# A change to a kernel

A Trainium2 kernel in raw Bass. Each change is traced through the code before it is run; then its result is given, and at the end why.

## The inputs

From the reference program:

~~~python
D_MODEL = 1024
BATCH = 1
SEQ = 256
DEPTH = 2
MEM_LEN = 256
HEAD_DIM = 64
LRU_WIDTH = 256
LRU_BLOCKS = 4
LRU_BLOCK = LRU_WIDTH // LRU_BLOCKS
CONV_WIDTH = 4
LRU_C = 8.0
FOX_HEADS = 8
FOX_WIDTH = FOX_HEADS * HEAD_DIM
RET_HEADS = 4
RET_WIDTH = RET_HEADS * HEAD_DIM
MIX_WIDTH = LRU_WIDTH + FOX_WIDTH + RET_WIDTH
SPLIT_SIZES = (LRU_WIDTH, LRU_WIDTH, FOX_WIDTH, FOX_WIDTH, FOX_WIDTH, FOX_HEADS, RET_WIDTH, RET_WIDTH, RET_WIDTH, RET_WIDTH)
IN_WIDTH = sum(SPLIT_SIZES)
CROSS_HEADS = 4
CROSS_HEAD_DIM = D_MODEL // CROSS_HEADS
D_FF = ((8 * D_MODEL + 3 * 256 - 1) // (3 * 256)) * 256
Q_BLOCK = 128
RET_CHUNK = 128
ROPE_THETA = 10000.0
EPS = 1e-6
DEPTH_2 = 1
D_MIX = D_MODEL
N_HEADS = 8
N_KV_HEADS = 2
D_ATTN = N_HEADS * HEAD_DIM
D_KV = N_KV_HEADS * HEAD_DIM
WINDOW = 128
BLOCK = 128
D_GMLP = D_MIX - D_ATTN
CHUNK = 128
N_GMLP_GROUPS = 8
GMLP_GROUP_DIM = D_GMLP // N_GMLP_GROUPS
D_IN = D_ATTN + 2 * D_KV + 2 * D_GMLP
N_EXPERTS = 16
CAPACITY_FACTOR = 2
def setup_inputs(seed=0):
    out = dict(first_inputs(seed))
    for name, value in second_inputs(seed + 1).items():
        if name != "x":
            out[name + "_2"] = value
    return out
def setup_inputs(seed=0):
    import zlib
    import numpy as np
    out = dict(_drawn_inputs(seed))
    spreads = {}
    factors = {'b_rg': 8.0,
     'b_ig': 8.0,
     'post_ffn_g': 3.208,
     'b_ada_2': 6.329,
     'norm_pre_mix_2': 3.564,
     'norm_post_mix_2': 4.075,
     'sink_2': 64.0,
     'sgu_ln_g_2': 21.609,
     'sgu_ln_b_2': 200.0,
     'b_s_2': 5.673,
     'norm_out_attn_2': 5.071,
     'norm_out_gmlp_2': 5.338,
     'norm_post_ffn_2': 4.462}
    for name, (base, spread) in spreads.items():
        noise = np.random.default_rng([zlib.crc32(name.encode()), seed]).standard_normal(out[name].shape)
        drawn = base * np.exp(spread * noise) if base else spread * noise
        out[name] = __import__('jax').numpy.asarray(drawn.astype(out[name].dtype))
    for name, factor in factors.items():
        out[name] = (out[name] * factor).astype(out[name].dtype)
    return out
~~~

## The kernel

This version passes the check below. Parts that the changes do not touch are left out, as marked.

~~~python
from contextlib import ExitStack
import math
import numpy as np
import concourse.bass as bass
from concourse import mybir
F32 = mybir.dt.float32
I32 = mybir.dt.int32
F32R = mybir.dt.float32r
ALU = mybir.AluOpType
ACT = mybir.ActivationFunctionType
AX = mybir.AxisListType
EPS = 1e-6
# ... lines 13 to 35 left out
        own = np.where(diff >= 0, np.exp(gamma[h] * np.maximum(diff, 0)), 0.0) / 8
# ... lines 37 to 47 left out
BIG = 5632
class Signals:
    def __init__(self, nc, ctx):
        self.nc, self.ctx, self.sems, self.count, self.value, self.first = nc, ctx, {}, {}, {}, True
    def sem(self, family):
        if family not in self.sems:
            self.sems[family] = self.ctx.enter_context(self.nc.semaphore("s_" + family))
        return self.sems[family]
    def up(self, family, *key, by=1):
        n = self.count[family] = self.count.get(family, 0) + by
        assert ((family, *key) not in self.value) if self.first else self.value[(family, *key)] == (family, n), (family, key)
        self.value[(family, *key)] = (family, n)
        return self.sem(family), by
    def step(self, family):
        self.count[family] = self.count.get(family, 0) + 1
        return self.sem(family), 1
    def now(self, family):
        return self.sem(family), self.count[family]
    def same(self, new, old):
        self.value[new] = self.value[old]
    def at(self, *name):
        family, n = self.value.get(name, (name[0], 1)) if self.first else self.value[name]
        return self.sem(family), n
# ... lines 71 to 75 left out
class Banks:
    def __init__(self):
        self.uses, self.reset = {}, None
        self.begin()
    def begin(self):
        self.next, self.held, self.n = 0, {}, [0] * 8
    def take(self, name, hold):
        i = self.next % 4
        while i in self.held.values():
            i = (i + 1) % 4
        self.next = i + 1
# ... lines 87 to 91 left out
    def give(self, name, i):
        self.n[i] += 1
        self.uses[name] = (i, self.n[i])
        return i, self.n[i]
# ... lines 96 to 107 left out
FILL = {("mix", 0): (("k", 0), ("k", 1), ("k", 2), ("k", 3)), ("post_mix", 0): (("v", 0), ("v", 1), ("v", 2), ("v", 3)),
# ... lines 109 to 115 left out
    def step(self, n=1):
        for _ in range(n):
            for jobs in self.lanes:
                if jobs:
                    try:
                        next(jobs[0])
                    except StopIteration:
                        jobs.pop(0)
# ... lines 124 to 128 left out
def place(c):
# ... lines 130 to 134 left out
def two(ap):
    return ap.rearrange("p (a b) -> p a b", a=2)
def part(pair, *ix):
    return [x[ix] for x in pair]
def memory(nc, ctx):
    M = Memory()
    def sb(name, shape, dt=F32, at=ctx):
        return at.enter_context(nc.sbuf_tensor(name, shape, dt))
    M.PS = ctx.enter_context(nc.psum_tensor("PS", [128, 8, 512], F32))
# ... lines 144 to 146 left out
    M.SEL = sb("SEL", [128, 2, 512], F32R)
    sb("above", [128, 1024])
    C1, N1 = CN1[:, 0:NCONST + 4096], CN1[:, NCONST + 4096:NCONST + 8192]
    M.CST, M.AD = C1[:, 0:NCONST], [C1[:, NCONST + 256 * i:NCONST + 256 + 256 * i] for i in range(2)]
    J1 = C1[:, NCONST + 512:NCONST + 512 + 3584]
    M.ID = M.CST[:, 0:128]
    M.XN, M.GA = (N1[:, 2048 * i:2048 * i + 2048].rearrange("p (a b) -> p a b", a=2) for i in range(2))
    M.PP = [J1[:, 512 * i:512 + 512 * i] for i in range(3)]
    M.PQ = [J1[:, 1536 + 512 * i:2048 + 512 * i] for i in range(2)]
    M.JK = J1[:, 2560:3584]
    M.DG, M.D2, M.D3 = (M.JK[:, 256 * i:256 * i + 256] for i in range(1, 4))
    M.TEMP = [M.JK[:, 256 * i:256 * i + 256] for i in range(4)]
    M.SQ = M.JK[:, 256:768]
    M.PT = sb("PT", [128, PC["n"]])
    M.X = sb("X", [128, 2, 1024])
    M.WR = sb("WR", [128, 8, 16])
    M.T = sb("T", [128, 288])
    M.CSN = sb("CSN", [128, 4, 32])
    M.WF = sb("WF", [128, 8, 8])
    M.ONE = sb("ONE", [128, 8], F32R)
    M.FH, M.FL = (sb(n, [128, 64], F32R)[:, 0:64].rearrange("p (a b) -> p a b", a=8) for n in ("FH", "FL"))
    with ExitStack() as first:
        M.S = sb("S", [128, 10240], F32, first)
        M.BD = sb("BD", [128, 4, 128], F32, first)
        M.MEM = [sb(n, [128, 8, 256], F32R, first) for n in ("MEMh", "MEMl")]
        M.HT = [sb(n, [128, 8, 256], F32R, first) for n in ("HTh", "HTl")]
        M.W = sb("W", [128, 2048 * NW], F32, first)
        M.SLOT = [M.W[:, 2048 * i:2048 * i + 2048] for i in range(NW)]
        M.SLOT = M.SLOT[-1:] + M.SLOT[:-1]
        M.WH = [sb(f"WH{i}", [128, 2048], F32R, first) for i in (1, 0)][::-1]
        M.WL = [sb(f"WL{i}", [128, 2048], F32R, first) for i in range(2)]
        M.MX = [sb(n, [128, 8, 256], F32R, first) for n in ("MXh", "MXl")]
    M.XS = sb("XS", [128, 8, 512])
    M.XP = [sb(f"XP{i}", [128, 2, 1024], F32R) for i in range(2)]
# ... lines 181 to 183 left out
    M.WRG, M.FOLD, M.LC, M.LP = BD[:, 0:144], BD[:, 144:160], M.WF[:, :, :].rearrange("p a b -> p (a b)")[:, 0:16], M.DG
    M.HF = N1[:, 0:2048].rearrange("p (a b) -> p a b", a=8)
    M.YA = N1[:, 0:2048].rearrange("p (a b) -> p a b", a=2)
    M.W1 = N1[:, 2048:3072].rearrange("p (a b) -> p a b", a=4)
    M.PLACE = [(11008 + BIG * i, 11008 + BIG * i + BIG) for i in range(5)]
    M.PLACE.insert(1, None)
    M.BIG = [WB[:, BIG * i:BIG * i + BIG] for i in range(5)]
    M.BIG.insert(1, C1[:, 320:320 + BIG])
    M.HALVES = [CN1[:, 320 + BIG:320 + BIG + BIG // 2], HALF[:, :]]
# ... lines 193 to 197 left out
    M.GB = view(9216, 1024)
    M.XN1, M.XE = view(7168, 2, 1024), view(2048, 2, 1024)
    M.QT, M.KT, M.V = view(0, 4, 256), view(1024, 4, 256), view(2048, 2, 512)
    M.XC, M.LY = view(3072, 2, 256), view(3584, 2, 256)
    M.A1, M.A2, M.A3, M.A4 = (view(4096 + 512 * i, 2, 256) for i in range(4))
    M.LX = view(5120, 2, 259)
    M.RQ, M.RK, M.RV, M.RG = (view(6144 + 512 * i, 2, 256) for i in range(4))
    M.QR, M.KR, M.S1 = view(8192, 2, 256), view(8704, 2, 256), view(9216, 2, 256)
# ... lines 206 to 214 stand in the diff
    M.AK = view(2048, 8, 128)
    M.AS = [M.AK[:, :, 32 * i:32 * i + 32] for i in range(4)]
    M.AW = [view(3072 + 2048 * i, 8, 256) for i in range(2)]
    M.K2, M.V2 = view(1024, 2, 256), view(1536, 2, 128)
    M.VG, M.UG = view(1792, 2, 512), view(2816, 2, 512)
    M.G1, M.G2 = view(3840, 2, 512), view(4864, 2, 512)
    M.WS, M.LN = view(5888, 8, 128), view(6912, 2, 512)
    M.AT, M.GM = view(7936, 2, 512), view(8960, 2, 512)
    M.HD = [view(4096 + 704 * i, 704) for i in range(2)]
    M.HH = [view(5504 + 704 * i, 22, 32) for i in range(2)]
    M.SG = [view(6912 + 256 * i, 256) for i in range(2)]
    M.R4 = view(7424, 2, 128)
    M.DN = [view(8192 + 1024 * i, 2, 512) for i in range(2)]
    M.small, at = {}, 0
# ... lines 229 to 233 left out
        M.small[name] = M.T[:, at:at + n]
        at += n
    return M
def tensor_program(e, C):
    up, at, same, M = C.sig.up, C.sig.at, C.sig.same, C.M
    PS, HT, MX, MEM, X, S = M.PS, M.HT, M.MX, M.MEM, M.X, M.S
# ... lines 240 to 247 left out
    def free(*use):
        return C.free(use)
# ... lines 250 to 257 left out
    def unit(name, l, kind, n, off=0):
        m = C.units.add(name, l, kind, n, off)
        i = m % 2
        e.wait_ge(*at("low", m))
        a = 8 if kind == "cols" else 2
        return m, [x[i][:, :].rearrange("p (a b) -> p a b", a=a) for x in (M.WH, M.WL)]
    def proj_t(name, l, n, src, to, off=0, norm=None):
        m, u = unit(name, l, "cols", n, off)
# ... lines 266 to 273 stand in the diff
                ins.then_inc(*up("unit", m))
# ... lines 275 to 277 left out
    def proj_r(name, l, n, src, to, off=0):
        m, u = unit(name, l, "cols", n, off)
        ps = two(take(to, hold=True))
# ... lines 281 to 289 left out
    def y_unit(name, l, n, src, y, of=None, start=False, last=False):
# ... lines 291 to 309 left out
    def turning(name, srcs, chunks):
        for k0 in range(0, chunks, 2):
            ps = two(take(("turn", name, k0)))
            for k in range(2):
                for t in range(2):
                    o, i = ps[:, k, 128 * t:128 * t + 128], srcs[t][:, 128 * (k0 + k):128 * (k0 + k) + 128]
                    ins = e.transpose(o, i, M.ID)
            ins.then_inc(*up("full", "turn", name, k0))
            yield
    def norming(name, rows=M.XN1, pad=0):
        for _ in range(1 + pad):
            yield
        e.wait_ge(*at("scaled_first", name, 1))
        e.wait_ge(*at("scaled_second", name, 1))
        yield from turning(name, [rows[:, 0, :], rows[:, 1, :]], 8)
    def busy(name, n):
        use = ("busy", *name)
        ps = take(use)
        for _ in range(n):
            ins = mm(ps[:, 0:256], M.ID, M.CST[:, 0:256], True, True)
        ins.then_inc(*C.freed(*use))
    def turn_tile(name, t):
        e.wait_ge(*at("scaled_first", name, t))
        for k0 in range(0, 8, 2):
            use, ps = ("turn", name, k0), two(PS[:, k0 // 2, :])
            if k0 == 4:
                e.wait_ge(*at("scaled_second", name, t))
            if t == 0:
                C.banks.give(use, 4 + k0 // 2)
            for k in range(k0, k0 + 2):
                ins = e.transpose(ps[:, k - k0, 128 * t:128 * t + 128], M.XN1[:, t, 128 * k:128 * k + 128], M.ID)
            if t:
                ins.then_inc(*up("full", *use))
    def pre_norm(name, pad=0):
        for _ in range(pad):
            yield
        turn_tile(name, 0)
        yield
        turn_tile(name, 1)
    def run_all(job):
        for _ in job:
            pass
# ... lines 352 to 355 left out
            proj_r("w_cv", l, n, MEM, ("v", l, n))
# ... lines 357 to 363 stand in the diff
            fill(layer, *u)
        nrm = pre_norm(name, int(len(units) == 1))
        beside.add(nrm)
        fill(layer, *units[-1])
        beside.finish(nrm)
# ... lines 369 to 374 left out
        ps, acc, ones = take(("ada", n)), products(i, M), M.CST[:, C_ONES:C_ONES + 128]
# ... lines 376 to 525 left out
        for w, src in (("tq", M.RQ), ("tk", M.RK)):
# ... lines 527 to 555 left out
    def cross(l):
# ... lines 557 to 609 left out
    def ffn(l):
# ... lines 611 to 629 left out
    for l in range(2):
        mixer(l)
        norm_after(("post_mix", l), ("cross", l), l)
        cross(l)
        norm_after(("post_cross", l), ("ffn", l), 1)
        ffn(l)
# ... lines 636 to 642 stand in the diff
            m, u = unit("w_in_2", 0, "cols", 2)
            ps = take(("kv2",))
            for k in range(8):
                mm3(ps[:, 0:256], part(u, slice(None), k, slice(0, 128)), part(HT, slice(None), k), k == 0, k == 7)
# ... lines 647 to 718 left out
        ps = take(("lc",))
# ... lines 720 to 727 left out
        for _ in turning(("gm",), [M.GM[:, 0, :], M.GM[:, 1, :]], 4):
# ... lines 729 to 736 left out
        for _ in turning(("at",), [M.AT[:, 0, :], M.AT[:, 1, :]], 4):
# ... lines 738 to 753 left out
        ps = take(("lgp", t))
# ... lines 755 to 766 left out
    ps = take(("lg",))
    for t in range(2):
        e.wait_ge(*free("lgp", t))
        ins = mm(ps[:, 16 * t:16 * t + 16], M.LP[:, 128 * t:128 * t + 128], M.FOLD, True, True)
# ... lines 771 to 773 left out
    ps = take(("aff_t",))
    e.wait_ge(*at("aff"))
    for t in range(2):
        ins = e.transpose(ps[0:16, 128 * t:128 * t + 128], aff[:, 16 * t:16 * t + 16], M.ID)
    ins.then_inc(*up("full", "aff_t"))
    busy(("exp", 3), 12)
    ps = take(("pos_t",))
    e.wait_ge(*at("pos"))
    for t in range(2):
        ins = e.transpose(ps[:, 16 * t:16 * t + 16], M.W1[0:16, 3, 128 * t:128 * t + 128], M.ID[0:16, 0:16])
# ... lines 784 to 786 left out
        ps = take((name, k))[:, a:b]
# ... lines 788 to 794 left out
    C.loads = 0
# ... lines 796 to 819 left out
        ps = spare(("sg", ex))
# ... lines 821 to 933 left out
def scalar_program(e, C):
    up, at, M, K = C.sig.up, C.sig.at, C.M, C.M.small
    PS, HT, MX, MEM, X = M.PS, M.HT, M.MX, M.MEM, M.X
    beside = Beside()
    step, now, free, freed = C.sig.step, C.sig.now, C.free, C.freed
    units = C.units.all
    done = set()
    here = 0
    def par(name, i=0, n=1):
        a = PC[name][0] + i
        return M.PT[:, a:a + n]
# ... lines 945 to 958 left out
    def unit(between=None, *args):
        nonlocal here
        ahead()
        here += 1
        if between:
            between(*args)
        beside.step(2)
    def full(*use):
        e.wait_ge(*at("full", *use))
        i, _ = C.banks.uses[use]
        return PS[:, (4 + i) % 8, :]
    def squares(name, src, ready, tiles=(0, 1)):
        for t in tiles:
            for h in range(2):
                e.wait_ge(*at(*ready, t, h))
                e.activation(M.XN1[:, t, 512 * h:512 * h + 512], src[:, t, 512 * h:512 * h + 512], ACT.Square, scale=1.0 / 32,
                             accum_out=K["ss4"][:, 2 * t + h:2 * t + h + 1]).then_inc(*up("sq", name, t, h))
    def scaled(name, src=X, dst=M.XN1):
        for t in range(2):
            e.wait_ge(*at("rstd", name, t))
            e.activation(dst[:, t, 512:1024], src[:, t, 512:1024], ACT.Copy, scale=K["rs"][:, t:t + 1]).then_inc(
                *up("scaled_second", name, t))
    def turning(name, dst, first, chunks, gain):
        for k0 in range(0, chunks, 2):
            ps = two(full("turn", name, k0))
            for k in (k0, k0 + 1):
                g = 1.0 if gain is None else gain[:, k:k + 1]
                e.activation(dst[0][:, first + k, :], ps[:, k - k0, :], ACT.Identity, scale=g).then_inc(*up("hi", name, k))
            yield
    def norming(name, gain, ready, src=X, dst=HT, rows=M.XN1, pad=0):
        squares(name, src, ready)
        yield
        scaled(name, src, rows)
        for _ in range(pad if pad else 1):
            yield
        yield from turning(name, dst, 0, 8, gain)
    def run_all(job):
        for _ in job:
            pass
    def post_squares(y, src=None):
# ... lines 999 to 1011 left out
    def norm_after(place, nrm, layer):
        units = FILL[place]
        if len(units) == 1:
            early()
            next(nrm)
        for n, u in enumerate(units[:-1]):
            unit()
            if n == (len(units) > 2):
                next(nrm)
            fill_out(layer, *u)
        if not units:
            next(nrm)
# ... lines 1024 to 1031 stand in the diff
            e.activation(K["sp2"][:, 2 * l:2 * l + 2], par(f"lam{l}", 0, 2), ACT.Abs).then_inc(*step("act_step"))
        e.wait_ge(*now("act_step"))
        e.activation(K["sp2"], K["sp2"], ACT.Exp, scale=-1.0).then_inc(*up("sp_exp"))
# ... lines 1035 to 1039 left out
        e.activation(K["cs"], par("c", 0, 8), ACT.Tanh, scale=0.5).then_inc(*up("c_tanh"))
        yield
# ... lines 1042 to 1050 stand in the diff
            e.wait_ge(*at("wf", l))
            e.activation(M.FH, M.WF[:, :, :], ACT.Copy).then_inc(*up("forget_high", l))
            yield
            e.wait_ge(*free("fz", l))
            e.activation(ZF[1], ZF[0], ACT.Abs).then_inc(*step("act_step"))
            e.wait_ge(*now("act_step"))
            e.activation(ZF[1], ZF[1], ACT.Exp, scale=-1.0).then_inc(*up("f_exp", l))
# ... lines 1058 to 1070 stand in the diff
            t1, t2 = flat(M.A1), flat(M.A2)
            e.activation(t1, flat(M.LY), ACT.Square).then_inc(*up("ly_sq", l))
            yield
            e.wait_ge(*at("ly_poly", l))
            e.activation(t2, t1, ACT.Tanh, scale=float(np.sqrt(2 / np.pi))).then_inc(*up("ly_tanh", l))
# ... lines 1076 to 1152 left out
        unit(heads, 1)
        k_out(1)
# ... lines 1155 to 1160 stand in the diff
        unit(heads, 5)
        e.activation(M.RV, two(full("rv", l)), ACT.Copy).then_inc(*freed("rv", l))
        unit(heads, 6)
        ps = two(full("rg", l))
        e.wait_ge(*at("rot", l, 0, 1))
        e.activation(M.S1, ps, ACT.Tanh, scale=0.5).then_inc(*up("rg_tanh", l))
# ... lines 1167 to 1187 left out
    def cross(l):
# ... lines 1189 to 1226 left out
    def ffn(l):
        for n in range(11):
# ... lines 1229 to 1244 left out
            e.activation(MX[0][:, 2 * i:2 * i + 2, :], A, ACT.Copy).then_inc(*up("f_hi", l, n))
# ... lines 1246 to 1248 left out
    e.activation(K["warm"], K["zero"], ACT.Square).then_inc(*step("act_step"))
    squares(("mix", 0), X, ("x",))
    scaled(("mix", 0))
    high(0)
    here = 0
    e.wait_ge(*at("par"))
    run_all(turning(("mix", 0), HT, 0, 8, par("pre_mix0", 0, 8)))
    early()
    for l in range(2):
        mixer(l)
        post_squares(("mix", l))
        norm_after(("post_mix", l), norming(("cross", l), par(f"pre_cross{l}", 0, 8), ("x", "mix", l)), l)
        cross(l)
        post_squares(("cross", l))
        norm_after(("post_cross", l), norming(("ffn", l), par(f"pre_ffn{l}", 0, 8), ("x", "cross", l)), 1)
        ffn(l)
        post_squares(("ffn", l))
        if l == 0:
            norm_after(("post_ffn", 0), norming(("mix", 1), par("pre_mix1", 0, 8), ("x", "ffn", 0)), 1)
    def second():
        nonlocal here
        squares(("mix2",), X, ("x", "ffn", 1))
        scaled(("mix2",))
        for k0 in (0, 4):
            ps = two(full("turn", ("mix2",), k0 + 2))
            for k in (k0 + 2, k0 + 3):
                if k >= 4:
                    e.wait_ge(*at("biased_low", k - 4))
# ... lines 1277 to 1283 stand in the diff
        def scores(h):
# ... lines 1285 to 1298 left out
        def step(i, between=None, *args):
            if 2 <= i < 10:
                turned(i - 2)
            if between:
                between(*args)
            if i < 8:
                scores(i)
# ... lines 1306 to 1308 left out
        def gelu_square(name, n):
            y, t1, _ = gelu_views(name, n)
# ... lines 1311 to 1315 left out
        def gelu_tanh(name, n):
            _, t1, t2 = gelu_views(name, n)
# ... lines 1318 to 1322 left out
        ps = full("kv2")
# ... lines 1324 to 1369 left out
        ins = e.activation(o, o, ACT.Exp, bias=K["amx"][:, t:t + 1], accum_out=K["asm"][:, t:t + 1])
    ins.then_inc(*up("aexp"))
    def xs_out(k, name="xs", a=0, b=512):
        e.activation(M.XS[:, k, a:b], full(name, k)[:, a:b], ACT.Identity, scale=K["gs"][:, 8 + k:9 + k],
                     bias=K["MT"][:, 16 + k:17 + k]).then_inc(*freed(name, k))
# ... lines 1375 to 1379 left out
        ps = full("sg", ex)
# ... lines 1381 to 1392 left out
def vector_program(e, C):
    up, at, M, K = C.sig.up, C.sig.at, C.M, C.M.small
    PS, HT, MX, MEM, X = M.PS, M.HT, M.MX, M.MEM, M.X
    beside = Beside()
    now, free, freed, same = C.sig.now, C.free, C.freed, C.sig.same
    units = C.units.all
    done = set()
    here = 0
    def par(name, i=0, n=1):
        a = PC[name][0] + i
        return M.PT[:, a:a + n]
    def step():
        return C.sig.step("dve_step")
    def own():
        e.wait_ge(*now("dve_step"))
    def ts(o, i, s1, s2, o1, o2=None):
        return e.tensor_scalar(o, i, s1, None, o1) if o2 is None else e.tensor_scalar(o, i, s1, s2, o1, o2)
    def stt(o, a, s, b, o1, o2):
        return e.scalar_tensor_tensor(out=o, in0=a, scalar=s, in1=b, op0=o1, op1=o2)
# ... lines 1412 to 1417 left out
    def low_half(m, p):
        i, c = m % 2, slice(1024 * p, 1024 * p + 1024)
        e.wait_ge(*at("high", m))
        e.tensor_tensor(M.WL[i][:, c], M.SLOT[m % NW][:, c], M.WH[i][:, c].bitcast(F32),
                        ALU.subtract).then_inc(*(up("low", m) if p else up("low", m, "half")))
        done.add(m)
# ... lines 1424 to 1427 left out
    def early():
        m = here + 1
        if m < len(units) and m not in done:
            low(m)
    def last_unit():
# ... lines 1433 to 1438 stand in the diff
        here += 1
        if between:
            between(*args)
        beside.step(2)
    def full(*use):
        e.wait_ge(*at("full", *use))
        i, _ = C.banks.uses[use]
        return PS[:, (4 + i) % 8, :]
    def mean_square(name, ready, t, out):
# ... lines 1448 to 1458 stand in the diff
            e.wait_ge(*at("hi", name, k0 + 1))
            for k in (k0, k0 + 1):
                g = 1.0 if gain is None else gain[:, k:k + 1]
                ins = stt(dst[1][:, first + k, :], ps[:, k - k0, :], g, dst[0][:, first + k, :].bitcast(F32), ALU.mult, ALU.subtract)
            ins.then_inc(*freed("turn", name, k0))
            yield
    def norming(name, gain, dst=HT, *rows, pad=0):
        norm_head(name, *rows)
# ... lines 1467 to 1472 stand in the diff
    def post_norm(y, gain, src=None, tmp=M.TMP, between=None, before_sum=None):
        for t in range(2):
            if t and between:
                between()
# ... lines 1477 to 1508 left out
    def ada_sum(i):
# ... lines 1510 to 1513 left out
        i, _ = C.banks.uses[("ada", n)]
        ps, sec, j = PS[:, 4 + i, :], n // 4, n % 4
# ... lines 1516 to 1520 left out
        if sec < 2:
            s = 8 * sec + 2 * j
            o, b, i = K["MT"][:, s:s + 2], par("b_ada", s, 2), ps[:, 0:2]
# ... lines 1524 to 1536 stand in the diff
            return
        for n in range(len(units) - 1):
            unit()
            if n == (len(units) > 2):
                next(nrm)
        beside.add(nrm)
        unit()
        beside.finish(nrm)
    def parameters():
# ... lines 1546 to 1569 left out
        stt(K["cs"], K["cs"], 1.0, par("c", 0, 8), ALU.add, ALU.mult).then_inc(*step())
        own()
        ts(K["cs"], K["cs"], 0.5, None, ALU.mult).then_inc(*up("cs"))
# ... lines 1573 to 1580 stand in the diff
        ins.then_inc(*step())
        own()
        turn = 2 * np.pi
# ... lines 1584 to 1589 left out
        for s in range(2):
            r = M.REST[:, s]
            ts(n_, p_, float(1 / turn), 0.25 * (1 - s), ALU.mult, ALU.add).then_inc(*step())
            own()
# ... lines 1594 to 1601 stand in the diff
            own()
            stt(r, n_, -c3, r, ALU.mult, ALU.add).then_inc(*step())
            own()
# ... lines 1605 to 1610 stand in the diff
        def forget():
            e.wait_ge(*at("forget_high", l))
            e.tensor_tensor(M.FL, M.WF[:, :, :], M.FH.bitcast(F32), ALU.subtract).then_inc(*up("forget_split", l))
# ... lines 1614 to 1627 left out
            ts(ZF[2], ZF[2], -1.0, None, ALU.add).then_inc(*step())
            own()
            e.tensor_tensor(ZF[2], ZF[1], ZF[2], ALU.subtract).then_inc(*step())
            own()
            e.tensor_tensor(ZF[3], ZF[3], ZF[2], ALU.add).then_inc(*step())
            own()
# ... lines 1634 to 1641 stand in the diff
        def recurrence():
            e.wait_ge(*free("lx", l))
            for c in range(2):
                o = M.XC[:, c, :]
                w = [par(f"conv_w{l}", 2 * j + c) for j in range(4)]
                ts(o, M.LX[:, c, 3:259], w[3], par(f"conv_b{l}", c), ALU.mult, ALU.add).then_inc(*step())
# ... lines 1648 to 1689 left out
        ps = two(full("lx", l))
# ... lines 1691 to 1699 left out
        for _ in range(3):
# ... lines 1701 to 1750 left out
        def retained():
            i, _ = C.banks.uses[("ry", l)]
# ... lines 1753 to 1770 left out
            stt(flat(M.A3), flat(M.A3), 0.5, flat(M.RG), ALU.mult, ALU.mult).then_inc(*up("gated", l))
# ... lines 1772 to 1779 stand in the diff
        if l == 0:
            beside.finish(memory)
        heads(7)
        for w, dst in (("tq", M.QR), ("tk", M.KR)):
# ... lines 1784 to 1799 left out
        for _ in FILL[("mix", l)][2:]:
# ... lines 1801 to 1803 left out
    def cross(l):
# ... lines 1805 to 1841 left out
    def ffn(l):
        for n in range(11):
# ... lines 1844 to 1862 left out
            e.tensor_tensor(MX[1][:, 2 * i:2 * i + 2, :], A, MX[0][:, 2 * i:2 * i + 2, :].bitcast(F32), ALU.subtract).then_inc(
# ... lines 1864 to 1866 left out
        if l:
# ... lines 1868 to 1874 stand in the diff
    for i in range(2):
        ins = e.tensor_copy(M.ONE[64 * i:64 * i + 64, :], M.ID[0:64, 0:8])
    ins.then_inc(*up("one_hot"))
    e.wait_ge(*at("par"))
    run_all(nrm)
    for l in range(2):
# ... lines 1881 to 1912 stand in the diff
        def scores(h):
# ... lines 1914 to 1917 left out
            stt(P, M.CST[:, C_DIST:C_DIST + 512], float(2.0 ** -(h + 1)), PS[:, h % 2, :], ALU.mult, ALU.add).then_inc(*up("sc_out", "second", h))
# ... lines 1919 to 1939 left out
        def head_step(i):
            if i < 8:
                scores(i)
            if 1 <= i < 9:
                factors(i - 1)
            if i >= 4 and i % 2 == 0:
                values(i - 4)
                values(i - 3)
# ... lines 1948 to 1950 left out
        def gelu_poly(name, n):
            y, t1, _ = gelu_views(name, n)
# ... lines 1953 to 1956 left out
        def gelu_out(name, n):
            y, _, t2 = gelu_views(name, n)
# ... lines 1959 to 1979 left out
        e.wait_ge(*at("gb", "mix2"))
        e.tensor_tensor(M.GA[:, 0, :], M.GA[:, 0, :], M.GB, ALU.mult).then_inc(*up("ga_mix"))
        ps = full("kv2")
        for j in range(2):
            for h in range(2):
                ins = e.tensor_copy(M.K2[64 * h:64 * h + 64, j, :], ps[64 * j:64 * j + 64, 0:256])
# ... lines 1986 to 2009 stand in the diff
        head_step(9)
        def spatial(t):
            ps = full("sgu", t)
            e.tensor_tensor(M.GM[:, t, :].rearrange("p (g c) -> p g c", g=8), ps.rearrange("p (g c) -> p g c", g=8),
                            par("b_s", 0, 8).unsqueeze(2).broadcast_to([128, 8, 64]), ALU.add).then_inc(*freed("sgu", t))
# ... lines 2015 to 2074 left out
        ins = stt(aff[:, c], lg[:, c], K["rs"][:, t:t + 1], M.LC, ALU.mult, ALU.add)
# ... lines 2076 to 2085 left out
        ins = ts(K["aff"][:, 16 * t:16 * t + 16], K["aff"][:, 16 * t:16 * t + 16], K["asm"][:, t:t + 1], None, ALU.mult)
# ... lines 2087 to 2091 left out
    for i in range(4):
        src = wk if i else at_
# ... lines 2094 to 2120 left out
    for ex in range(16):
# ... lines 2122 to 2133 left out
        for hf in range(2):
# ... lines 2135 to 2137 left out
            for t in range(2 if ex < 15 else 0):
                o = M.YA[:, t, 512 * hf:512 * hf + 512]
                e.wait_ge(*at("full", "scat", ex, hf, t))
                i, _ = C.banks.uses[("scat", ex, hf, t)]
# ... lines 2142 to 2149 left out
def gpsimd_program(e, C):
# ... lines 2151 to 2158 left out
    def post_rstd(y):
        for t in range(2):
            e.wait_ge(*at("pms", *y, t))
            power(K["rs2"][:, t:t + 1], K["ms"][:, t:t + 1], 1).then_inc(*up("prs", *y, t))
    def gain(row, *to):
        e.dma_start(M.GB, row.broadcast_to([128, 1024])).then_inc(*up("gb", *to, by=16))
    e.memset(K["mhalf"], -0.5)
    e.memset(K["zero"], 0.0)
    e.memset(flat(M.BD[:, :, :]), 0.0).then_inc(*up("set"))
# ... lines 2168 to 2174 stand in the diff
                for h in range(2):
                    key = (l,) if (g, c, h) == (1, 1, 1) else (l, g, c, h)
# ... lines 2177 to 2248 left out
def sync_program(e, C, out):
    up, at, same, M, K, D = C.sig.up, C.sig.at, C.sig.same, C.M, C.M.small, C.D
    units = C.units.all
    def load_unit(m):
        name, l, kind, n, off = units[m]
        w, a = D[name][l], 8
        src = w[:, 256 * n + off:256 * n + off + 256] if kind == "cols" else w[256 * n:256 * n + 256, :]
# ... lines 2256 to 2291 left out
    def buffer():
# ... lines 2293 to 2298 left out
        else:
            lo, hi = M.PLACE[i]
# ... lines 2301 to 2312 left out
    for ex in range(16):
        for wname in ("w_gate_2", "w_up_2", "w_down_2"):
            w = D[wname][0, ex].rearrange("(p r) d -> p (r d)", p=128)
            for i in range(4):
                if c == EXTRA:
# ... lines 2318 to 2320 left out
                    for h in range(2):
                        lo = BIG * i + BIG // 2 * h
# ... lines 2323 to 2325 left out
                if c == EXTRA + 1:
                    lo = BIG * i
# ... lines 2328 to 2335 left out
                if (ex, wname, i) == (15, "w_down_2", 3):
                    for j, piece in enumerate(PIECES):
                        lo, hi = 512 * piece[0], 512 * piece[-1] + 512
# ... lines 2339 to 2347 left out
class Shared:
# ... lines 2349 to 2351 left out
    def free(self, *use):
        use = use[0] if len(use) == 1 and isinstance(use[0], tuple) else use
        i, k = self.banks.uses[use]
        return self.sig.sem(f"bank{i}"), k
    def freed(self, *use):
        i, _ = self.banks.uses[use]
        return self.sig.sem(f"bank{i}"), 1
def program(nc, D, out):
    with ExitStack() as ctx:
# ... lines 2361 to 2370 left out
        def _(e):
            tensor_program(e, C)
        @block.scalar
        def _(e):
            scalar_program(e, C)
        @block.vector
        def _(e):
            vector_program(e, C)
        @block.gpsimd
        def _(e):
            gpsimd_program(e, C)
        @block.sync
        def _(e):
# ... lines 2384 to 2388 left out
def layout(inputs):
    g = {k: np.ascontiguousarray(inputs[k]) for k in _DIRECT}
    def rows(a):
# ... lines 2392 to 2422 left out
~~~

## The check

Each version is built for the chip and then run in the instruction-level simulator with its race detector on. The run must end, and the outputs must be finite and agree with the reference within bounds. A version can fail by a data race, a semaphore race, a deadlock, NaN or inf, wrong values, a read of memory that it has not written, or a refusal by the build. The simulator fills memory that was never written with NaN and refuses most reads of bytes that still belong to an earlier tile. The race detector takes semaphore waits and drains, with what follows from them, as order. Queue order serves between TensorE's matmuls and transposes, except in the row-tile case below; on another engine it does not order a compute instruction's write after an earlier compute instruction's read, whatever the distance. It also counts as data races, when nothing orders them, two engines on one PSUM bank and 32-partition quadrant, reads included; two matmuls from different row tiles of one tiling mode into one bank and quadrant; and two Pool instructions in which different Q7 cores both read or both write the same 16 partitions, the cores being counted from each operand's start partition. A wait on an engine's compute instruction covers its earlier compute instructions. Most reads of SBUF or PSUM bytes last written under another tensor's name are refused, padding included.

## Change 1, to the kernel above

~~~diff
--- before.py
+++ after.py
@@ -206,9 +206,9 @@
     M.R1, M.R2 = (v.rearrange("p (t h f) -> p t h f", t=2, h=4) for v in (M.DG, M.D2))
     M.ZF = [v[0:8, :] for v in (M.DG, M.D2, M.D3, M.JK[:, 0:256])]
     M.CN = M.MX[0][0:72, 6, :]
-    M.ANG = M.S[:, 9216:9280].rearrange("p (t f) -> p t f", t=2)
-    M.TURNS = M.S[:, 9280:9344].rearrange("p (t f) -> p t f", t=2)
-    M.REST = M.S[:, 9344:9472].rearrange("p (s t f) -> p s t f", s=2, t=2)
+    M.ANG = M.S[:, 9728:9792].rearrange("p (t f) -> p t f", t=2)
+    M.TURNS = M.S[:, 9792:9856].rearrange("p (t f) -> p t f", t=2)
+    M.REST = M.S[:, 9856:9984].rearrange("p (s t f) -> p s t f", s=2, t=2)
     M.CQ, M.TMP = view(0, 8, 256), view(0, 2, 1024)
     M.CV, M.CK = M.XN, N1[:, 2048:4096].rearrange("p (a b) -> p a b", a=8)
     M.A = [view(512 * i, 2, 256) for i in range(2)]
@@ -266,8 +266,8 @@
         ps = two(take(to, hold=True))
         for j in range(2):
             for k in range(8):
-                if norm and j == 0 and k % 2 == 0:
-                    e.wait_ge(*at("biased_low", k + 1) if norm == ("mix2",) else free("turn", norm, k))
+                if norm and j == 0:
+                    e.wait_ge(*at("biased_low", k) if norm == ("mix2",) else at("lo", norm, k))
                 ins = mm3(ps[:, j, :], part(u, slice(None), k, slice(128 * j, 128 * j + 128)), part(src, slice(None), k),
                           k == 0, k == 7)
             if j:
@@ -357,7 +357,7 @@
     def norm_after(place, name, layer):
         units = FILL[place]
         if not units:
-            busy(name, 9)
+            busy(name, 10)
             run_all(pre_norm(name))
             return
         for u in units[:-1]:
@@ -636,7 +636,7 @@
         if l == 0:
             norm_after(("post_ffn", 0), ("mix", 1), 1)
     def second():
-        busy(("mix2", 0), 9)
+        busy(("mix2", 0), 10)
         run_all(pre_norm(("mix2",)))
         busy(("mix2", 1), 2)
         def keys_values():
@@ -1024,8 +1024,9 @@
         next(nrm)
         if units:
             unit()
+        run_all(nrm)
+        if units:
             fill_out(layer, *units[-1])
-        run_all(nrm)
     def parameters():
         e.wait_ge(*at("par"))
         for l in range(2):
@@ -1042,9 +1043,10 @@
         yield
         yield
         yield
+        yield
+    def rotary():
         e.wait_ge(*at("rest_angle"))
         e.activation(M.CSN[:, :, :].rearrange("p (s t) f -> p s t f", s=2), M.REST, ACT.Sin).then_inc(*up("rot_table"))
-        yield
     def mixer(l):
         ZF = M.ZF
         def forget():
@@ -1058,13 +1060,8 @@
             yield
             e.wait_ge(*at("f_one", l))
             e.activation(ZF[3], ZF[2], ACT.Ln).then_inc(*up("f_log", l))
-            yield
-            yield
-            e.wait_ge(*at("f_sum", l))
-            e.wait_ge(*at("f_zero", l))
-            e.activation(M.CN[0:8, :], ZF[0], ACT.Copy, scale=-1.0).then_inc(*up("f_high", l))
-            yield
-            yield
+            for _ in range(4):
+                yield
         def recurrence():
             yield
             yield
@@ -1155,6 +1152,8 @@
         unit(heads, 2)
         v_out(1)
         unit(heads, 3)
+        if l == 0:
+            rotary()
         e.activation(M.S1, two(full("rq", l)), ACT.Copy).then_inc(*freed("rq", l))
         unit(heads, 4)
         e.activation(M.QR, two(full("rk", l)), ACT.Copy).then_inc(*freed("rk", l))
@@ -1277,7 +1276,7 @@
                 ins = e.activation(M.TEMP[k % 4], ps[:, k % 2, :], ACT.Identity, scale=K["gs"][:, k:k + 1], bias=K["MT"][:, k:k + 1])
             ins.then_inc(*freed("turn", ("mix2",), k0 + 2))
             for k in range(k0, k0 + 4):
-                e.wait_ge(*free("turn", ("mix2",), k - k % 2))
+                e.wait_ge(*(free("turn", ("mix2",), k - k % 2) if k % 4 > 1 else at("biased", k)))
                 e.activation(HT[0][:, k, :], M.TEMP[k % 4], ACT.Copy).then_inc(*up("hi", ("mix2",), k))
         def q_out(n):
             e.activation(M.QT[:, 2 * n:2 * n + 2, :], two(full("q2", n)), ACT.Copy, scale=0.125).then_inc(*freed("q2", n))
@@ -1433,6 +1432,7 @@
         nonlocal here
         ahead(1)
         here += 1
+        low_half(here, 0)
     def unit(between=None, *args):
         nonlocal here
         ahead()
@@ -1448,11 +1448,23 @@
         e.wait_ge(*ready)
         stt(K["ms"][:, t:t + 1], K["ss4"][:, 2 * t:2 * t + 1], EPS, K["ss4"][:, 2 * t + 1:2 * t + 2], ALU.add, ALU.add).then_inc(
             *up(out, *name, t))
-    def norm_head(name, src=X, dst=M.XN1):
+    def norm_head(name, src=X, dst=M.XN1, together=False, between=None):
+        if together:
+            for t in range(2):
+                mean_square((name,), at("sq", name, t, 1), t, "ms")
+        if between:
+            between()
         for t in range(2):
-            mean_square((name,), at("sq", name, t, 1), t, "ms")
+            if not together:
+                mean_square((name,), at("sq", name, t, 1), t, "ms")
             e.wait_ge(*at("rstd", name, t))
             ts(dst[:, t, 0:512], src[:, t, 0:512], K["rs"][:, t:t + 1], None, ALU.mult).then_inc(*up("scaled_first", name, t))
+    def normed(name, gain):
+        for k in range(8):
+            ps = two(full("turn", name, k - k % 2))
+            e.wait_ge(*at("hi", name, k))
+            stt(HT[1][:, k, :], ps[:, k % 2, :], gain[:, k:k + 1], HT[0][:, k, :].bitcast(F32), ALU.mult, ALU.subtract).then_inc(
+                *up("lo", name, k))
     def turning(name, dst, first, chunks, gain):
         for k0 in range(0, chunks, 2):
             ps = two(full("turn", name, k0))
@@ -1467,6 +1479,10 @@
         for _ in range(1 + pad):
             yield
         yield from turning(name, dst, 0, 8, gain)
+    def layer_norming(name, gain, between=None):
+        norm_head(name, together=name != ("mix", 0), between=between)
+        yield
+        normed(name, gain)
     def run_all(job):
         for _ in job:
             pass
@@ -1524,13 +1540,13 @@
         else:
             o, b, i = K["MT"][:, 8 * sec - 8:8 * sec], par("b_ada", 8 * sec, 8), ps[:, 0:8]
         stt(o, i, 1.0 if sec in (1, 4) else 0.0, b, ALU.add, ALU.add).then_inc(*freed("ada", n))
-    def norm_after(place, nrm):
+    def norm_after(place, name, gain):
         units = FILL[place]
+        nrm = layer_norming(name, gain, None if len(units) > 1 else lambda: low_half(here + len(units), 1))
         if len(units) < 2:
-            m = here + len(units)
-            low_half(m, 0)
+            if units:
+                low_half(here + 1, 0)
             next(nrm)
-            low_half(m, 1)
             for _ in units:
                 unit()
             run_all(nrm)
@@ -1573,8 +1589,10 @@
         yield
         e.wait_ge(*at("sm"))
         e.tensor_copy(K["amx"], K["posf"].bitcast(I32)).then_inc(*step())
+        for _ in range(4):
+            yield
+    def rotary():
         e.wait_ge(*at("cst"))
-        yield
         own()
         for t in range(2):
             ins = ts(M.ANG[:, t, :], M.CST[:, C_FREQ:C_FREQ + 32], K["amx"][:, t:t + 1], None, ALU.mult)
@@ -1594,8 +1612,9 @@
             ts(n_, n_, big, None, ALU.add).then_inc(*step())
             own()
             ts(n_, n_, -big, None, ALU.add).then_inc(*step())
-            yield
-            own()
+            own()
+            if s == 0:
+                yield
             stt(r, n_, -c1, p_, ALU.mult, ALU.add).then_inc(*step())
             own()
             stt(r, n_, -c2, r, ALU.mult, ALU.add).then_inc(*step())
@@ -1605,6 +1624,9 @@
             ts(r, r, (1 - s) * np.pi / 2, -3.1415925, ALU.add, ALU.max).then_inc(*step())
             own()
             ts(r, r, 3.1415925, None, ALU.min).then_inc(*(up("rest_angle") if s else step()))
+            if s == 0:
+                own()
+                yield
         yield
     def mixer(l):
         ZF = M.ZF
@@ -1634,8 +1656,11 @@
             stt(ZF[2], ZF[0], 0.0, ZF[3], ALU.min, ALU.subtract).then_inc(*step())
             yield
             own()
-            e.tensor_tensor_scan(ZF[0], ZF[2], K["zero"][0:8, :].broadcast_to([8, 256]), 0.0, ALU.add, ALU.add).then_inc(*up("f_sum", l))
-            e.wait_ge(*at("f_high", l))
+            e.tensor_tensor_scan(ZF[0], ZF[2], K["zero"][0:8, :].broadcast_to([8, 256]), 0.0, ALU.add, ALU.add).then_inc(*step())
+            e.wait_ge(*at("f_zero", l))
+            own()
+            ts(M.CN[0:8, :], ZF[0], -1.0, None, ALU.mult).then_inc(*step())
+            own()
             stt(M.CN[64:72, :], ZF[0], -1.0, M.CN[0:8, :].bitcast(F32), ALU.mult, ALU.subtract).then_inc(*up("forget", l))
             yield
             yield
@@ -1772,8 +1797,10 @@
             for _ in range(6):
                 yield
             yield from turning(("ret", l), MX, 6, 2, None)
+        turns = iter(()) if l else rotary()
         for i in range(7):
             heads(i)
+            next(turns, None)
         ps = two(full("rg", l))
         e.wait_ge(*at("rg_tanh", l))
         stt(flat(M.RG), flat(M.S1), 1.0, flat(ps), ALU.add, ALU.mult).then_inc(*freed("rg", l))
@@ -1868,7 +1895,7 @@
             last_unit()
         else:
             unit()
-    nrm = norming(("mix", 0), par("pre_mix0", 0, 8))
+    nrm = layer_norming(("mix", 0), par("pre_mix0", 0, 8))
     next(nrm)
     low(0)
     e.wait_ge(*at("id"))
@@ -1881,32 +1908,30 @@
         mixer(l)
         e.wait_ge(*at("gb", "mix", l))
         post_norm(("mix", l), M.GB, between=None if l else ahead)
-        norm_after(("post_mix", l), norming(("cross", l), par(f"pre_cross{l}", 0, 8)))
+        norm_after(("post_mix", l), ("cross", l), par(f"pre_cross{l}", 0, 8))
         cross(l)
         e.wait_ge(*at("gb", "cross", l))
         post_norm(("cross", l), M.GB, before_sum=None if l else early)
-        norm_after(("post_cross", l), norming(("ffn", l), par(f"pre_ffn{l}", 0, 8)))
+        norm_after(("post_cross", l), ("ffn", l), par(f"pre_ffn{l}", 0, 8))
         ffn(l)
         e.wait_ge(*at("gb", "ffn", l))
         post_norm(("ffn", l), M.GB, before_sum=None if l else early)
         if l == 0:
-            norm_after(("post_ffn", 0), norming(("mix", 1), par("pre_mix1", 0, 8)))
+            norm_after(("post_ffn", 0), ("mix", 1), par("pre_mix1", 0, 8))
     def second():
         nonlocal here
         e.wait_ge(*free("ada", 23))
         e.tensor_tensor(K["gs"][:, 0:8], par("npm2", 0, 8), K["MT"][:, 8:16], ALU.mult)
         e.tensor_tensor(K["gs"][:, 8:16], par("npf2", 0, 8), K["MT"][:, 24:32], ALU.mult).then_inc(*up("gs"))
-        low_half(here, 0)
-        norm_head(("mix2",))
-        low_half(here, 1)
+        norm_head(("mix2",), together=True, between=lambda: low_half(here, 1))
         e.wait_ge(*at("gs"))
         for k0 in (0, 4):
             ps = two(full("turn", ("mix2",), k0))
             for k in (k0, k0 + 1):
                 if k >= 4:
                     e.wait_ge(*at("biased_low", k - 4))
-                ins = ts(M.TEMP[k % 4], ps[:, k % 2, :], K["gs"][:, k:k + 1], K["MT"][:, k:k + 1], ALU.mult, ALU.add)
-            ins.then_inc(*freed("turn", ("mix2",), k0))
+                ts(M.TEMP[k % 4], ps[:, k % 2, :], K["gs"][:, k:k + 1], K["MT"][:, k:k + 1], ALU.mult, ALU.add).then_inc(
+                    *up("biased", k))
             for k in range(k0, k0 + 4):
                 e.wait_ge(*at("hi", ("mix2",), k))
                 e.tensor_tensor(HT[1][:, k, :], M.TEMP[k % 4], HT[0][:, k, :].bitcast(F32), ALU.subtract).then_inc(*up("biased_low", k))
@@ -1986,24 +2011,24 @@
         ins.then_inc(*up("k2"))
         unit()
         head_step(0)
-        unit()
         head_step(1)
+        unit()
         head_step(2)
+        head_step(3)
         unit()
         gelu_poly("v", 0)
-        head_step(3)
         gelu_out("v", 0)
         head_step(4)
+        head_step(5)
         unit()
         gelu_poly("v", 1)
-        head_step(5)
         gelu_out("v", 1)
         layer_norm_head()
         head_step(6)
+        head_step(7)
         unit()
         gelu_poly("u", 0)
         layer_norm()
-        head_step(7)
         gelu_out("u", 0)
         head_step(8)
         gelu_poly("u", 1)
@@ -2168,7 +2193,7 @@
     e.wait_ge(*at("set"))
     for l in range(2):
         rstd(("mix", l))
-        e.wait_ge(*free("turn", ("mix", l), 6))
+        e.wait_ge(*at("lo", ("mix", l), 7))
         e.dma_start(M.WF[:, :, :], D["w_in"][l][:, 2048:2056].rearrange("(k p) n -> p k n", p=128)).then_inc(*up("wf", l, by=16))
         for g, wg in enumerate(("w_rg", "w_ig")):
             for c in range(2):
~~~

### Trace

1. The hunks in order.
 - `M.ANG`, `M.TURNS`, `M.REST`: columns of `M.S` move up by 512 each (9728 to 9984 of 10240).
 - `proj_t`: the wait becomes `at("biased_low", k)` or `at("lo", norm, k)`, for every k at j = 0.
 - Tensor `norm_after` and `second`: `busy` 9 becomes 10.
 - Scalar `norm_after`: `run_all(nrm)` goes before the last `fill_out`.
 - Scalar `parameters`: the Sin moves into `rotary()`, called in `mixer(0)` after `unit(heads, 3)`.
 - Scalar `forget`: the `M.CN[0:8]` write is removed, with its waits on `f_sum` and `f_zero`.
 - Scalar mix2: the wait before the HT copy becomes `free(...)` or `at("biased", k)`.
 - Vector `last_unit`: gains `low_half(here, 0)`.
 - Vector `norm_head`: gains `together` and `between`; `normed` and `layer_norming` are new (semaphore `lo`).
 - Vector `norm_after`: takes name and gain.
 - Vector `rotary()`: split off and interleaved with `heads(i)`.
 - Vector `forget`: writes `M.CN[0:8]` itself.
 - Vector mix2: `biased` replaces `freed("turn", ("mix2",), k0)`.
 - Vector `head_step`s are reordered.
 - GpSimd: the WF load waits for `at("lo", ("mix", l), 7)`.

2. The rotary views. ANG is 9728:9792, TURNS 9792:9856, REST 9856:9984, so they abut without overlap and end below 10240. `M.S1` is `view(9216, 2, 256)`, ending at 9728 if `view` indexes `M.S`; the new place therefore avoids S1, while the old one lay inside it. The definition of `view` is left out. No printed view enters 9728:9984 in the mixer: the printed `M.GB` is `view(9216, 1024)`, which would cover 9216:10240. Does the gain DMA into GB meet ANG or REST? The order of `gain(...)` calls is left out, so this stays undecided.

3. Scalar `rotary()` waits on `rest_angle`, raised by vector's s = 1 pass. Vector runs `heads(i)` and then `next(turns, None)`. Resumption 1 runs to the yield in s = 0; resumption 2 runs to the `if s == 0` yield at the end; resumption 3 runs s = 1 to the final yield. So `rest_angle` rises after `heads(2)`. Scalar waits for it after `unit(heads, 3)`, and vector's trips 0 to 2 need nothing of scalar's from later than that in the printed lines. No cycle shows.

4. Vector `forget`. The scan now increments `dve_step`; `own()` waits for it, then `ts(M.CN[0:8, :], ZF[0], -1.0, ...)` writes, `own()` again, then the `stt` reads `M.CN[0:8, :]`. The removed scalar waits were `f_sum` and `f_zero`; the first is replaced by `own()`, the second by `e.wait_ge(*at("f_zero", l))` placed before the write. CN is F32R and the output conversion is an ordinary one. This place is ordered.

5. `normed`, first trip. Tensor's `turn_tile` gives use `("turn", name, k0)` the index 4 + k0/2, and `full` maps it to `PS[:, (4 + i) % 8, :]`. For k0 = 0, i = 4 and the bank is 0; `two` cuts the 512 columns into two 256-column halves of that one bank (2 KiB).
 Scalar's `turning` is unchanged: `for k in (k0, k0 + 1)` it issues `e.activation(dst[0][:, first + k, :], ps[:, k - k0, :], ...)` with `up("hi", name, k)`. So k = 0 reads columns 0:256 of bank 0 and k = 1 reads columns 256:512 of bank 0.
 Vector at k = 0: `e.wait_ge(*at("hi", name, k))`, then `stt(HT[1][:, k, :], ps[:, k % 2, :], ...)`, reading columns 0:256 of bank 0.

6. Is scalar's k = 1 read ordered with vector's k = 0 read? Vector's wait covers only the scalar instruction that raised `hi` 0 and earlier ones. Scalar's k = 1 activation comes after it, and nothing between the two activations waits for vector. The old generator had `e.wait_ge(*at("hi", name, k0 + 1))` before either half, which put both scalar reads first; `normed` does not take that line over. So ScalarE and VectorE read the same bank on all 128 partitions unordered. The Trainium skill's PSUM page states that two engines on one bank and quadrant collide, reads against reads included, even at disjoint columns; the check counts it too.

7. Other trips. k = 2: bank 1, vector after `hi` 2, scalar's k = 3 still open: the same. k = 6: bank 3, scalar's k = 7 open. Odd k is ordered against its own bank, since `hi` 1 covers both scalar reads. So four pairs per norm are exposed, first in `("mix", 0)`, where vector's `run_all(nrm)` runs `normed` beside scalar's `run_all(turning(("mix", 0), HT, 0, 8, ...))`. Scalar starts k = 1 right as `hi` 0 rises, so the accesses overlap in time too.

8. The removed `freed("turn", name, k0)`. `give` still does `self.n[i] += 1` for i = 4 to 7 at every pre-norm, but `normed` raises only `lo`. Does any remaining wait count those? Scalar's mix2 line keeps `free("turn", ("mix2",), k - k % 2)` for k % 4 > 1. For k = 2 the use has i = 5. The pre-norms are cross, ffn for two layers, mix 1, mix2, and mix 0 if its tensor side, left out, also uses `pre_norm`. The wanted value is then about 7, while on the printed lines `bank5` gets only scalar's one `freed` of mix2. That wait would never be met, unless a left-out line of `Banks` resets the counts between. It lies far later, in `second`, after two layers.

9. The mix2 banks themselves. Vector reads uses k0 = 0 and 4 (banks 0, 2), scalar k0 + 2 (banks 1, 3). They do not share a bank. TEMP: scalar's copy for k % 4 < 2 waits for `biased` k; vector's subtract reads `TEMP[k % 4]` after `hi`. Rewriting TEMP at k = 4 waits for `biased_low` 0. Ordered.

10. `proj_t`: `at("lo", norm, k)` is raised by `stt` into `HT[1]`, itself after `hi` k, so both halves of HT are ready at matmul k. The later GpSimd wait on `lo` 7 likewise covers all reads it replaced.

11. `low_half`: `norm_after` for one unit issues half 0 before and half 1 through `between`; for several units `last_unit` supplies half 0. `last_unit`'s callers are partly left out, so the pairing is not fully checkable.

12. Weighing. Two faults stand: the shared-bank read in `normed`, certain from the first layer norm, and the unpaid bank count at mix2, which would stall much later and rests on left-out bank bookkeeping. The first is met in the opening pre-norm, before any stall. The forecast is a data race, on PSUM bank 0 between ScalarE's k = 1 read and VectorE's k = 0 read.

Verdict before the run: it fails with a data race (chance of passing: 5 in 100).

### Result

The version failed with a data race.

~~~text
PsumBankConflict: PSUM bank conflict (core 0): DVE READ(PS) and the earlier Activation READ(PS) both use PSUM bank 0, partitions 0-31, and nothing orders them: the earlier instruction is Activation instruction #10 and engine DVE is only synchronized with Activation instructions through #9.
Prior Instruction I-10658 : ACT Activation out=[dt.float32r@HTh_set+256:[[2048, 128], [1, 256]]] in=[dt.float32@PS_set+256:[[4096, 128], [1, 256]], 0, dt.float32@PT_set+1:[[176, 128], [1, 1]], 0] func=ActivationFunctionType.Identity  update:S[s_hi]++1
Current Instruction I-12123 : DVE TensorScalarPtr wait:S[s_hi]>=1 out=[dt.float32r@HTl_set:[[2048, 128], [1, 256]]] in=[dt.float32@PS_set:[[4096, 128], [1, 256]], dt.float32@PT_set:[[176, 128], [1, 1]], dt.float32@HTh_set:[[2048, 128], [1, 256]]] op0=AluOpType.mult reverse0=False op1=AluOpType.subtract reverse1=False apply_transpose=False is_tensor_scalar_addr=False is_scalar_tensor_tensor=True is_tensor_tensor_scan=False negate_second_output=False  update:S[s_lo]++1
~~~

## Trying a fix

Steps 5 to 7 found it: DVE waits for s_hi 1, instruction #9, while Activation #10 reads PS+256 in bank 0. A repair can wait for the pair's odd `hi`. Step 8's unpaid counts would likely stall next; odd chunks can pay them through `freed`, mix2 included.

~~~diff
--- before.py
+++ after.py
@@ -268,5 +268,5 @@
             for k in range(8):
                 if norm and j == 0:
-                    e.wait_ge(*at("biased_low", k) if norm == ("mix2",) else at("lo", norm, k))
+                    e.wait_ge(*at("biased_low", k) if norm == ("mix2",) else free("turn", norm, k - 1) if k % 2 else at("lo", norm, k))
                 ins = mm3(ps[:, j, :], part(u, slice(None), k, slice(128 * j, 128 * j + 128)), part(src, slice(None), k),
                           k == 0, k == 7)
@@ -1277,5 +1277,5 @@
             ins.then_inc(*freed("turn", ("mix2",), k0 + 2))
             for k in range(k0, k0 + 4):
-                e.wait_ge(*(free("turn", ("mix2",), k - k % 2) if k % 4 > 1 else at("biased", k)))
+                e.wait_ge(*(free("turn", ("mix2",), k - k % 2) if k % 4 else at("biased", k)))
                 e.activation(HT[0][:, k, :], M.TEMP[k % 4], ACT.Copy).then_inc(*up("hi", ("mix2",), k))
         def q_out(n):
@@ -1463,7 +1463,7 @@
         for k in range(8):
             ps = two(full("turn", name, k - k % 2))
-            e.wait_ge(*at("hi", name, k))
+            e.wait_ge(*at("hi", name, k + 1 - k % 2))
             stt(HT[1][:, k, :], ps[:, k % 2, :], gain[:, k:k + 1], HT[0][:, k, :].bitcast(F32), ALU.mult, ALU.subtract).then_inc(
-                *up("lo", name, k))
+                *(freed("turn", name, k - 1) if k % 2 else up("lo", name, k)))
     def turning(name, dst, first, chunks, gain):
         for k0 in range(0, chunks, 2):
@@ -1932,5 +1932,5 @@
                     e.wait_ge(*at("biased_low", k - 4))
                 ts(M.TEMP[k % 4], ps[:, k % 2, :], K["gs"][:, k:k + 1], K["MT"][:, k:k + 1], ALU.mult, ALU.add).then_inc(
-                    *up("biased", k))
+                    *(freed("turn", ("mix2",), k0) if k % 2 else up("biased", k)))
             for k in range(k0, k0 + 4):
                 e.wait_ge(*at("hi", ("mix2",), k))
@@ -2194,5 +2194,5 @@
     for l in range(2):
         rstd(("mix", l))
-        e.wait_ge(*at("lo", ("mix", l), 7))
+        e.wait_ge(*free("turn", ("mix", l), 6))
         e.dma_start(M.WF[:, :, :], D["w_in"][l][:, 2048:2056].rearrange("(k p) n -> p k n", p=128)).then_inc(*up("wf", l, by=16))
         for g, wg in enumerate(("w_rg", "w_ig")):
~~~

Each vector read of banks 0 to 3 in `normed` now follows both scalar reads of its pair. Every pair pays its bank once again, as in the passing kernel, and tensor still waits per chunk. The risks left are the left-out callers of `last_unit`, the order of the moved rotary columns against left-out uses of `M.S`, and the reordered `head_step` calls, any of which the early race could have hidden. Chance of passing: 77 in 100.

The patched version passed the check.

The pass confirms that waiting for each pair's odd `hi` cures the bank conflict; the patched version was not run on a chip. Vector's even chunk no longer starts before scalar's second read of its bank, and two such reads with nothing to order them are what the check refuses. The restored `freed` counts, and the waits moved back to them, were not run alone. That the failing version would stall on those counts was a guess at left-out lines.

## Why change 1 failed

The deciding rule is the check's, and the PSUM page of the Trainium skill states it too: two engines on one bank and quadrant collide, reads included. Before the change, `e.wait_ge(*at("hi", name, k0 + 1))` in VectorE's `turning` put both scalar reads of a bank first.

A chip would likely be harmed (not run): the skill reports that a ScalarE read against a VectorE read of one bank raises the error and mostly returns wrong data.

The trace in hindsight. The forecast was right, by the right cause. Steps 5 and 6 decided it. Two other steps hold a false statement. Step 2 says that no printed view enters 9728:9984 in the mixer, but `M.GB`, which it names next and whose load for the mixer's norm it leaves undecided, covers those columns. Step 11 has `last_unit` supply half 0 for several units, where `between` is None. Its `low_half(here, 0)` pairs with `low_half(here + len(units), 1)` when there are no units, and with `low_half(here, 1)` at mix2. The four exposed pairs per norm (k = 0, 2, 4, 6), and `rest_angle` after `heads(2)`, recount as the trace has them.

Step 8's `bank5` shortfall is neither confirmed nor refuted: the first run stopped earlier, and the patched version pays every count again. Its 7 recounts as 6 plus `("mix", 0)`. The reset of `n` is printed, in `begin`; any call of it after `__init__` lies in left-out lines.

The patched version leaves step 2's rotary placement and step 11's halves as the change wrote them, so its pass speaks for both in the simulator. Steps 2, 8 and 11 rested on left-out lines; step 7's overlap in time was inferred.

To carry over. When a wait on the last of several reads of a PSUM bank is split into one wait per chunk, check which chunks share the bank and a 32-partition quadrant, and whether the other engine's next access there is still open, even if both only read.
